# A change to a kernel

A Trainium2 kernel in raw Bass. Each change is traced through the code before it is run; then its result is given, and at the end why.

## The inputs

From the reference program:

~~~python
D_MODEL = 1024
BATCH = 1
SEQ = 512
DEPTH = 2
HEAD_DIM = 64
N_HEADS_A = D_MODEL // (2 * HEAD_DIM)
N_KV_GROUPS = 2
HEADS_PER_GROUP = N_HEADS_A // N_KV_GROUPS
A_WIDTH = N_HEADS_A * HEAD_DIM
KV_WIDTH = N_KV_GROUPS * HEAD_DIM
ROPE_DIM = HEAD_DIM // 4
ROPE_THETA = 500000.0
CMP_BLOCK = 32
CMP_STRIDE = 16
CMP_HIDDEN = 2 * HEAD_DIM
SEL_BLOCK = 64
SEL_TOPK = 16
WINDOW = 512
Q_CHUNK = 128
N_BRANCH = 3
CONV_WIDTH = 3
B_WIDTH = D_MODEL - A_WIDTH
P_IN = A_WIDTH + 6 * KV_WIDTH + N_BRANCH * N_HEADS_A + 3 * B_WIDTH
POOL_WINDOWS = (2, 4, 8, 16)
POOL_GROUP = D_MODEL // len(POOL_WINDOWS)
D_FF = 2816
N_EVEN = (DEPTH + 1) // 2
N_ODD = DEPTH // 2
EPS = 1e-6
NEG = -1e30
kernel_name = 'hybrid_nsa_shortconv_pool_macaron'
_drawn_inputs = setup_inputs
def setup_inputs(seed: int = 0) -> dict:
    key = jax.random.key(seed)
    ks = jax.random.split(key, 20)
    f32 = jnp.float32
    def nrm(k, shape, fan_in):
        return jax.random.normal(k, shape, f32) * (fan_in ** -0.5)
    def gain(k, shape):
        return 1.0 + 0.02 * jax.random.normal(k, shape, f32)
    x = jax.random.normal(ks[0], (BATCH, SEQ, D_MODEL), f32)
    positions = jnp.broadcast_to(jnp.arange(SEQ, dtype=jnp.int32), (BATCH, SEQ))
    return {
        'x': x,
        'positions': positions,
        'ffn_norm': gain(ks[1], (DEPTH, 2, D_MODEL)),
        'ffn_w_gate': nrm(ks[2], (DEPTH, 2, D_MODEL, D_FF), D_MODEL),
        'ffn_w_up': nrm(ks[3], (DEPTH, 2, D_MODEL, D_FF), D_MODEL),
        'ffn_w_down': nrm(ks[4], (DEPTH, 2, D_FF, D_MODEL), D_FF),
        'mix_norm': gain(ks[5], (DEPTH, D_MODEL)),
        'hyb_w_in': nrm(ks[6], (N_EVEN, D_MODEL, P_IN), D_MODEL),
        'hyb_q_norm': gain(ks[7], (N_EVEN, HEAD_DIM)),
        'hyb_k_norm': gain(ks[8], (N_EVEN, N_BRANCH, HEAD_DIM)),
        'hyb_cmp_pos': 0.02 * jax.random.normal(ks[9], (N_EVEN, 2, CMP_BLOCK, HEAD_DIM), f32),
        'hyb_cmp_w1': nrm(ks[10], (N_EVEN, 2, CMP_BLOCK * HEAD_DIM, CMP_HIDDEN), CMP_BLOCK * HEAD_DIM),
        'hyb_cmp_w2': nrm(ks[11], (N_EVEN, 2, CMP_HIDDEN, HEAD_DIM), CMP_HIDDEN),
        'hyb_conv_w': nrm(ks[12], (N_EVEN, CONV_WIDTH, B_WIDTH), CONV_WIDTH),
        'hyb_w_out': nrm(ks[13], (N_EVEN, A_WIDTH + B_WIDTH, D_MODEL), A_WIDTH + B_WIDTH),
        'pool_w': nrm(ks[14], (N_ODD, len(POOL_WINDOWS), POOL_GROUP, POOL_GROUP), POOL_GROUP),
        'pool_scale': 0.5 + 0.05 * jax.random.normal(ks[15], (N_ODD, D_MODEL), f32),
    }
def setup_inputs(seed=0):
    import zlib
    import numpy as np
    out = dict(_drawn_inputs(seed))
    spreads = {}
    factors = {'ffn_norm': 3.444,
     'hyb_q_norm': 8.0,
     'hyb_k_norm': 8.0,
     'hyb_cmp_pos': 8.0,
     'pool_scale': 8.0}
    for name, (base, spread) in spreads.items():
        noise = np.random.default_rng([zlib.crc32(name.encode()), seed]).standard_normal(out[name].shape)
        drawn = base * np.exp(spread * noise) if base else spread * noise
        out[name] = jnp.asarray(drawn.astype(out[name].dtype))
    for name, factor in factors.items():
        out[name] = (out[name] * factor).astype(out[name].dtype)
    return out
~~~

## The kernel

This version passes the check below. Parts that the changes do not touch are left out, as marked.

~~~python
from contextlib import ExitStack
import numpy as np
import concourse.bass as bass
from concourse import mybir
F32 = mybir.dt.float32
F32R = mybir.dt.float32r
BF16 = mybir.dt.bfloat16
I32 = mybir.dt.int32
ALU = mybir.AluOpType
ACT = mybir.ActivationFunctionType
AX_X = mybir.AxisListType.X
P = 128
T = 512
D = 1024
KD = D // P
# ... lines 16 to 18 left out
DH = 64
# ... lines 20 to 22 left out
NCP = 32
EPS = 1e-6
# ... lines 25 to 43 left out
for ffn in range(4):
# ... lines 45 to 55 left out
def tile_order(version):
    return [*range(LATE, KD), *range(LATE)] if version == 2 else [*range(KD)]
STATS = ["x0", "x1", "ks", "kw", "q0", "q1", "q2", "kc", "q3", "x2", "x3", "x4", "x5"]
AUX = ["rows", "pos", "rot_ks", "rot_kw", "t_vs", "t_vw", "t_gates", "rot_q0", "rot_q1", "rot_q2", "w2", "rot_kc",
       "t_vc", "rot_q3"]
R_FFN, R_MIX, R_PSC, R_CONV, R_QN, R_KN, R_POS, N_ROWS = 0, 32, 48, 56, 68, 69, 72, 104
# ... lines 62 to 67 left out
def shape_constants():
# ... lines 69 to 72 left out
    c[:, C_BLK:C_BLK + P] = (r[:, None] // DH == r[None, :] // DH)
    for d in range(P):
        if d % DH < 8:
            c[d + 8, C_ROT + d] = -1.0
        elif d % DH < 16:
            c[d - 8, C_ROT + d] = 1.0
        if d % DH < 16:
# ... lines 80 to 98 left out
def at_least(eng, sem, value):
    if isinstance(value, int) and value <= 0:
        return
    eng.wait_ge(sem, value)
def build(nc, A, out):
    with ExitStack() as ctx:
        def sb(name, shape, dt=F32, where=ctx):
            return where.enter_context(nc.sbuf_tensor(name, shape, dt))
        def sem(name):
            return ctx.enter_context(nc.semaphore(name))
        consts = sb("consts", [P, N_CONST])
        ident_b = sb("ident_b", [P, P], BF16)
        mask_b = sb("mask_b", [P, P + NQ * NCP], BF16)
        cols = sb("cols", [P, N_ROWS])
        x_t = sb("x_t", [P, KD * T])
        xg_hi = sb("xg_hi", [P, KD * T], F32R)
        xg_lo = sb("xg_lo", [P, KD * T], F32R)
        raw = sb("raw", [P, 4, KH2 * P])
        w_hi = sb("w_hi", [P, 2, KH2 * P], F32R)
        w_lo = sb("w_lo", [P, 2, KH2 * P], F32R)
        work = sb("work", [P, 2, T])
        work2 = sb("work2", [P, T])
        sq = sb("sq", [P, T])
        ss = sb("ss", [P, T])
        ms = sb("ms", [P, T])
        rstd = sb("rstd", [P, T])
        cos_t = sb("cos_t", [P, TE])
        sin_t = sb("sin_t", [P, TE])
# ... lines 127 to 133 stand in the diff
            pos_i = sb("pos_i", [1, T], I32, once)
            pos_f = sb("pos_f", [1, T], F32, once)
        with ExitStack() as ffn_ctx:
            act_hi = sb("act_hi", [P, KF * T], F32R, ffn_ctx)
            act_lo = sb("act_lo", [P, KF * T], F32R, ffn_ctx)
        with ExitStack() as mix_ctx:
            def mb(name, shape, dt=F32):
                return sb(name, shape, dt, mix_ctx)
# ... lines 142 to 159 left out
            hid = mb("hid", [P, 2, 2, DH])
            hid_hi = mb("hid_hi", [P, 2, DH], F32R)
            hid_lo = mb("hid_lo", [P, 2, DH], F32R)
            kcv = mb("kcv", [P, 2, DH])
            kcm = mb("kcm", [P, 2, DH])
# ... lines 165 to 168 left out
        with ExitStack() as pool_ctx:
            h_pad = sb("h_pad", [P, KD, TE], F32, pool_ctx)
            sum_a = sb("sum_a", [P, 2, TE], F32, pool_ctx)
            sum_b = sb("sum_b", [P, 2, TE], F32, pool_ctx)
            diff = sb("diff", [P, 2, 2 * T], F32, pool_ctx)
        ps_s = ctx.enter_context(nc.psum_tensor("ps_s", [P, 4, T], F32))
        ps_y = ctx.enter_context(nc.psum_tensor("ps_y", [P, 2, T], F32))
        ps_stat = ctx.enter_context(nc.psum_tensor("ps_stat", [P, T], F32))
# ... lines 177 to 192 left out
        ss_step = sem("ss_step")
        stat_done = sem("stat_done")
        ms_ready = sem("ms_ready")
        root_ready = sem("root_ready")
# ... lines 197 to 205 left out
        pool_step = sem("pool_step")
# ... lines 207 to 219 left out
        gained = sem("gained")
# ... lines 221 to 277 left out
        def head_tiles(name):
            return STATS.index(name) - STATS.index("ks") + 1
# ... lines 280 to 287 left out
        def _(sp):
            for q in range(NQ):
                sp.dma_start(x_in[:, q, :], A["x"][0, q * P:(q + 1) * P, :]).then_inc(x_landed[q], 16)
            def load(n, i, *parts):
                at_least(sp, lo_ready, n - 3 + 4 * i)
                for dst, src in parts:
                    sp.dma_start(dst, src).then_inc(raw_landed[n % 4], 16)
# ... lines 295 to 321 left out
            with sp.Fori(0, 4) as i:
                for u, col in enumerate((COL_Q, COL_U, COL_GC, COL_GB)):
                    n = U_LOOP + u
                    if u == 0:
                        load(n, i, *((slot(n)[:, :, g * DH:(g + 1) * DH],
                                      blocks_of(w_in[:, bass.ds(i * DH + g * 4 * DH, DH)])) for g in range(2)))
# ... lines 328 to 330 left out
            for d in range(KD):
                n = U_OUT + d
                w = w_out[:, d * P:(d + 1) * P]
                load(n, 0, *((slot(n)[g * DH:(g + 1) * DH, 0:4, :],
                              w[g * 4 * DH:(g + 1) * 4 * DH, :].rearrange("(j p) f -> p j f", p=DH)) for g in range(2)),
# ... lines 336 to 349 left out
        def _(pe):
            mm = nc.tensor.matmul
            def three(bank, hi, lo, x_hi, x_lo, first, last, **kw):
                mm(bank, hi, x_hi, start=first, stop=False, **kw)
                mm(bank, hi, x_lo, start=False, stop=False, **kw)
                return mm(bank, lo, x_hi, start=False, stop=last, **kw)
            def stat(index, weights, source, cols_=T):
                at_least(pe, ms_ready, index)
                mm(ps_stat[:, 0:cols_], weights, source, start=True, stop=True).then_inc(stat_done, 1)
            def unit(n, i, bank, x_hi, x_lo, k0=0, first=True, last=True, version=None):
                pe.wait_ge(lo_ready, n + 1 + 4 * i)
                order = range(BLOCKS[n]) if version is None else tile_order(version)
                for place, k in enumerate(order):
                    if version is not None:
                        pe.wait_ge(xg_lo_ready, KD * XG_OF[version] + place + 1)
# ... lines 365 to 368 left out
            def up(ffn, version, i, peeled):
                for u in range(4):
                    n, f = U_FFN[ffn] + u, 2 * i + u // 2
                    at_least(pe, up_scaled if u % 2 else gate_scaled, KF * ffn + f - 1)
                    fresh = peeled and u == 0
                    unit(n, i, ps_s[:, (u % 2) * 2 + u // 2, :], xg_hi, xg_lo,
                         version=version if fresh else None)
                    if fresh:
                        pe.wait_ge(ss_step, KD * (version + 1))
                        stat(STATS.index(f"x{version}"), ones, ss[:, :])
            def down(ffn, version_out, i):
                for u in range(4):
                    n, d, h = U_FFN[ffn] + 2 * KF + u, 2 * i + u // 2, u % 2
                    if h == 0:
                        pe.wait_ge(x_ready, KD * version_out + d - 1)
                    pe.wait_ge(act_lo_ready, KF * ffn + (h + 1) * KH2)
                    unit(n, i, ps_y[:, u // 2, :], act_hi, act_lo, k0=h * KH2, first=(h == 0), last=(h == 1))
            def run_ffn(ffn, version, version_out):
                up(ffn, version, 0, True)
                with pe.Fori(1, KF // 2) as i:
                    up(ffn, version, i, False)
                with pe.Fori(0, KD // 2) as i:
                    down(ffn, version_out, i)
# ... lines 392 to 396 left out
            for d in range(KD):
                at_least(pe, x_ready, d - 1)
# ... lines 399 to 404 left out
            run_ffn(0, 0, 1)
            def project(n, i, p, **kw):
                at_least(pe, proj_scaled, p - 3 + 4 * i)
                unit(n, i, ps_s[:, p % 4, :], xg_hi, xg_lo, **kw)
            def aux_start(name, i=0):
                pe.wait_ge(aux_free, AUX.index(name) + i)
            def head_stat(name, tile, i=0):
                pe.wait_ge(head_sq, head_tiles(name) + i)
                pe.wait_ge(ms_ready, STATS.index(name) + i)
                mm(ps_stat[:, :], block_ones, tile, start=True, stop=True).then_inc(stat_done, 1)
            def rotate(name, slot_, i=0):
                aux_start("rot_" + name, i)
                pe.wait_ge(gained, head_tiles(name) + i)
# ... lines 418 to 439 left out
            project(U_MIX, 0, 0, version=1)
            pe.wait_ge(ss_step, KD * 2)
            stat(STATS.index("x1"), ones, ss[:, :])
            project(U_MIX + 1, 0, 1)
            project(U_MIX + 2, 0, 2)
            head_stat("ks", sq[:, :])
            project(U_MIX + 3, 0, 3)
            head_stat("kw", sq[:, :])
            rotate("ks", 0)
            project(U_MIX + 4, 0, 4)
            rotate("kw", 1)
# ... lines 451 to 457 left out
            def project_four(b, i, extra=None):
                for u in range(4):
# ... lines 460 to 462 left out
                    if u == 1:
                        head_stat("q3" if b else "q0", sq[:, :], i)
                        if extra:
                            extra[1]()
                    if u == 2:
                        if extra:
                            extra[2]()
                        rotate("q3" if b else "q0", 0, i)
# ... lines 471 to 479 left out
            def kc_stat():
                pe.wait_ge(head_sq, head_tiles("kc"))
                pe.wait_ge(ms_ready, STATS.index("kc"))
                mm(ps_stat[:, 0:2 * NCP], block_ones, kcm[:, 0, :], start=True, stop=True).then_inc(stat_done, 1)
            def kc_rotate():
                aux_start("rot_kc")
                pe.wait_ge(gained, head_tiles("kc"))
                mm(ps_aux[:, 0:2 * NCP], rot, kcv[:, 0, :], start=True, stop=True).then_inc(aux_done, 1)
            def vc_turn():
                aux_start("t_vc")
                for g in range(2):
                    t = nc.tensor.transpose(ps_aux[0:NCP, g * DH:(g + 1) * DH], kcv[0:DH, 1, g * NCP:(g + 1) * NCP],
                                            ident[0:DH, 0:DH])
                t.then_inc(aux_done, 1)
            project_four(3, 0, (kc_stat, kc_rotate, vc_turn))
            def scores(j, s):
                j, s = j + s // 8, s % 8
                g, c = s // 4, s % 4
                width = (c + 1) * P
                pe.wait_ge(qp_lo_ready, 2 * j + g + 1)
                at_least(pe, exp_done, 8 * j + s - 1)
                query = q_parts[:, g, c * P:(c + 1) * P]
                for br in range(2):
                    bank = ps_s[:, 2 * (s % 2) + br, :]
                    mm(bank[:, 0:width], query, k_hi[:, br, g, 0:width], start=True, stop=False)
                    mm(bank[:, c * P:width], ident_b[:, :], mask_b[:, 0:P], start=False, stop=False)
                    last_mm = mm(bank[:, 0:width], query, k_lo[:, br, g, 0:width], start=False, stop=True)
                last_mm.then_inc(qk_done, 1)
            def scores_c(j, g):
# ... lines 509 to 511 left out
                for c in range(NQ):
                    bank = ps_stat[:, c * NCP:(c + 1) * NCP]
# ... lines 514 to 518 left out
            def turn_c(j, g):
                pe.wait_ge(c_p_scaled, 2 * j + g + 1)
                for c in range(NQ):
                    t = nc.tensor.transpose(ps_stat[0:NCP, c * P:(c + 1) * P], prob_c[:, c, :], ident)
# ... lines 523 to 563 left out
            pe.wait_ge(ms_ready, STATS.index("q3") + 1)
# ... lines 565 to 587 left out
            run_ffn(1, 2, 3)
            run_ffn(2, 3, 4)
            pe.wait_ge(ss_step, KD * 5)
            stat(STATS.index("x4"), ones, ss[:, :])
# ... lines 592 to 602 left out
            run_ffn(3, 5, 6)
            for d in range(KD):
                pe.wait_ge(x_ready, KD * 6 + d + 1)
                at_least(pe, out_copied, d - 1)
# ... lines 607 to 611 left out
        def _(act):
            def copy(dst, src):
                return nc.scalar.copy(dst, src)
            def split(n, i=0):
                at_least(act, unit_done, n - 1 + 4 * i)
                act.wait_ge(raw_landed[n % 4], landed_by(n) + 16 * DMAS[n] * i)
                copy(w_hi[:, n % 2, 0:BLOCKS[n] * P], raw[:, n % 4, 0:BLOCKS[n] * P]).then_inc(hi_ready, 1)
            def pool_x(g):
                for o in range(2):
                    take_x(5, 2 * g + o, R_FFN + 24)
            def xg_high(d, gain):
                nc.scalar.activation(tile_of(xg_hi, d), tile_of(x_t, d), ACT.Copy,
                                     scale=cols[:, bass.ds(gain + d, 1)]).then_inc(xg_hi_ready, 1)
            def take_x(version, d, gain):
                at_least(act, ss_step, KD * version + d)
                act.wait_ge(x_ready, KD * version + d + 1)
# ... lines 628 to 633 stand in the diff
                    split(U_FFN[ffn] + 4 * b + u + 2, i)
                    if u % 2 == 0:
                        act.wait_ge(gate_scaled, KF * ffn + f + 1)
                        nc.scalar.activation(work[:, u // 2, :], work[:, u // 2, :], ACT.Silu).then_inc(silu_ready, 1)
                    else:
                        act.wait_ge(a_ready, KF * ffn + f + 1)
                        copy(tile_of(act_hi, f), work[:, u // 2, :]).then_inc(act_hi_ready, 1)
            def down(ffn, version_out, gain, b, i, last=False):
                for u in range(4):
                    d = 2 * (b + i) + u // 2
                    n = U_FFN[ffn] + 2 * KF + 4 * b + u + 2
                    if n < U_END:
# ... lines 646 to 652 stand in the diff
                up(ffn, KF // 2 - 1, 0)
                if ffn == 0:
                    rope_tables()
                with act.Fori(0, KD // 2 - 1) as i:
                    down(ffn, version_out, gain, 0, i)
                down(ffn, version_out, gain, KD // 2 - 1, 0)
            def rope_tables():
                act.wait_ge(turn_ready, 1)
# ... lines 661 to 663 left out
                nc.scalar.activation(cos_t[:, 0:T], turns, ACT.Sin, scale=-1.0,
                                     bias=half[:, :]).then_inc(trig_ready, 1)
            act.dma_start(rows[R_FFN:R_MIX, :], A["ffn_norm"].rearrange("l h (k p) -> (l h k) p", p=P)).then_inc(rows_landed, 16)
            act.dma_start(rows[R_MIX:R_PSC, :], A["mix_norm"].rearrange("l (k p) -> (l k) p", p=P)).then_inc(rows_landed, 16)
            act.dma_start(rows[R_PSC:R_CONV, :], A["pool_scale"].rearrange("l (k p) -> (l k) p", p=P)).then_inc(rows_landed, 16)
            act.dma_start(rows[R_CONV:R_QN, :], A["hyb_conv_w"].rearrange("l i (k p) -> (l i k) p", p=P)).then_inc(rows_landed, 16)
            for g in range(2):
                act.dma_start(rows[R_QN:R_KN, g * DH:(g + 1) * DH], A["hyb_q_norm"]).then_inc(rows_landed, 16)
                act.dma_start(rows[R_KN:R_POS, g * DH:(g + 1) * DH], A["hyb_k_norm"][0]).then_inc(rows_landed, 16)
            act.dma_start(rows[R_POS:N_ROWS, :], A["hyb_cmp_pos"].rearrange("l c (j e) d -> (l c j) (e d)", e=2)).then_inc(rows_landed, 16)
            act.dma_start(consts[:, :], A["consts"]).then_inc(const_landed, 16)
            act.dma_start(pos_i[:, :], A["positions"]).then_inc(pos_landed, 16)
            for g in range(2):
                act.dma_start(w2_raw[:, :, g, :], A["hyb_cmp_w2"][0].rearrange("c h d -> h c d")).then_inc(w2_landed, 16)
            act.wait_ge(const_landed, 16)
            copy(ident_b[:, :], ident).then_inc(consts_cast, 1)
            copy(mask_b[:, :], consts[:, C_MASK:C_CMASK + NQ * NCP]).then_inc(consts_cast, 1)
            act.wait_ge(aux_free, 1)
            for d in range(KD):
# ... lines 683 to 689 stand in the diff
            def split_keys(br):
                act.wait_ge(rope_ready, head_tiles("ks") + br)
                for g in range(2):
                    for h in range(2):
                        last = copy(k_hi[h * DH:(h + 1) * DH, br, g, :], work[g * DH:(g + 1) * DH, br, :])
                last.then_inc(k_hi_ready, 1)
            def split_values(br):
                act.wait_ge(aux_done, AUX.index("t_vs") + br + 1)
# ... lines 698 to 701 left out
            def tanh(c):
                act.wait_ge(gelu_in, c + 1)
                nc.scalar.activation(hid[:, 1, c, :], hid[:, 1, c, :], ACT.Tanh, scale=0.7978845608028654).then_inc(gelu_tanh, 1)
# ... lines 705 to 707 left out
            def kc_square():
                square_in = kcv[:, 0, :]
                act.wait_ge(aux_free, AUX.index("w2") + 1)
                nc.scalar.activation(kcm[:, 0, :], square_in, ACT.Square).then_inc(head_sq, 1)
            def kc_split():
                act.wait_ge(rope_ready, head_tiles("kc"))
                for g in range(2):
                    last = copy(kc_hi[:, g, :], kcv[:, 0, g * NCP:(g + 1) * NCP])
                last.then_inc(kc_hi_ready, 1)
# ... lines 717 to 731 stand in the diff
            split_keys(1)
            split_blocks(0)
            split(U_W1 + 1)
            split_values(0)
            split_blocks(1)
            split(U_W1 + 2)
            split_values(1)
            split(U_W1 + 3)
            act.wait_ge(aux_done, AUX.index("t_gates") + 1)
            nc.scalar.activation(gate[:, 0, :], ps_aux[:, 0:NQ * 24], ACT.Exp, scale=-1.0).then_inc(gate_exp, 1)
            tanh(0)
            split_hidden(0)
            split(U_LOOP)
            split(U_LOOP + 1)
            tanh(1)
            split_hidden(1)
            def project_four(b, i):
                for u in range(4):
# ... lines 750 to 757 stand in the diff
                        act.wait_ge(ob_ready, b + i + 1)
                        copy(tile_of(ob_hi, b + i), work2[:, :]).then_inc(ob_hi_ready, 1)
            with act.Fori(0, 3) as i:
                project_four(0, i)
            kc_square()
            project_four(3, 0)
            def split_query(j, g):
                act.wait_ge(rope_ready, head_tiles("q3"))
                at_least(act, qk_done, 8 * j - 4 + 4 * g)
                rows_ = slice(g * DH, (g + 1) * DH)
                copy(q_parts[rows_, g, :], qf[rows_, bass.ds(j * T, T)]).then_inc(qp_hi_ready, 1)
            def exps(j, s):
                j, s = j + s // 8, s % 8
                c = s % 4
                width = (c + 1) * P
                act.wait_ge(negmax_ready, 8 * j + s + 1)
                for br in range(2):
                    last = nc.scalar.activation(prob[:, s % 2, br * T:br * T + width], ps_s[:, 2 * (s % 2) + br, 0:width],
                                                ACT.Exp, bias=small[:, s % 2, br:br + 1], scale=DH ** -0.5,
                                                accum_out=small[:, s % 2, 2 + br:3 + br])
                last.then_inc(exp_done, 1)
            def exps_c(j, g):
                act.wait_ge(c_negmax_ready, 2 * j + g + 1)
                for c in range(NQ):
                    last = nc.scalar.activation(prob_c[:, c, :], ps_stat[:, c * NCP:(c + 1) * NCP], ACT.Exp,
                                                bias=small_c[:, 0, c:c + 1], scale=DH ** -0.5,
                                                accum_out=small_c[:, 1, c:c + 1])
                last.then_inc(c_exp_done, 1)
            def split_c(j, g):
                act.wait_ge(c_pt_done, 2 * j + g + 1)
                copy(ptc[:, 0, :], ps_stat[0:NCP, :]).then_inc(c_pt_hi_ready, 1)
# ... lines 789 to 795 left out
            def split_output(j, pair):
                act.wait_ge(pv_done, 4 * j + pair + 1)
                g, c = pair // 2, pair % 2
                rows_ = slice(g * DH, (g + 1) * DH)
# ... lines 800 to 819 left out
            exps(0, 0)
            exps_c(0, 0)
            with act.Fori(0, 3) as j:
                attend(j, False)
            attend(3, True)
            for d in range(KD):
                split(U_OUT + d + 2)
                take_x(2, d, R_FFN + 8 if d >= LATE else None)
# ... lines 828 to 835 stand in the diff
                if g:
                    split(U_POOL + g + 1)
# ... lines 838 to 844 stand in the diff
            stt = nc.vector.scalar_tensor_tensor
            ts = nc.vector.tensor_scalar
            steps = [0]
            def then(ins):
                steps[0] += 1
                ins.then_inc(dve_step, 1)
                dve.wait_ge(dve_step, steps[0])
            def split(n, i=0):
                dve.wait_ge(hi_ready, n + 1 + 4 * i)
# ... lines 854 to 864 stand in the diff
                stt(tile_of(xg_lo, d), tile_of(x_t, d), cols[:, bass.ds(gain + d, 1)], f32(tile_of(xg_hi, d)),
                    ALU.mult, ALU.subtract).then_inc(xg_lo_ready, 1)
            def up(ffn, version, b, i):
                for u in range(4):
                    n, f = U_FFN[ffn] + 4 * b + u, 2 * (b + i) + u // 2
                    split(n + 2, i)
                    dve.wait_ge(unit_done, n + 1 + 4 * i)
                    dve.wait_ge(root_ready, STATS.index(f"x{version}") + 1)
                    if u % 2 == 0:
                        tt(work[:, u // 2, :], ps_s[:, u // 2, :], rstd[:, :], ALU.mult).then_inc(gate_scaled, 1)
                    else:
                        a = work[:, u // 2, :]
                        tt(work2[:, :], ps_s[:, 2 + u // 2, :], rstd[:, :], ALU.mult).then_inc(up_scaled, 1)
                        dve.wait_ge(silu_ready, KF * ffn + f + 1)
                        dve.wait_ge(up_scaled, KF * ffn + f + 1)
                        tt(a, a, work2[:, :], ALU.mult).then_inc(a_ready, 1)
                        dve.wait_ge(act_hi_ready, KF * ffn + f + 1)
                        tt(tile_of(act_lo, f), a, f32(tile_of(act_hi, f)), ALU.subtract).then_inc(act_lo_ready, 1)
            def down(ffn, version_out, gain, b, i):
                for u in range(4):
                    n, d = U_FFN[ffn] + 2 * KF + 4 * b + u, 2 * (b + i) + u // 2
                    if n + 2 < U_END:
                        split(n + 2, i)
                    if u % 2:
                        dve.wait_ge(unit_done, n + 1 + 4 * i)
                        stt(tile_of(x_t, d), ps_y[:, u // 2, :], 0.5, tile_of(x_t, d), ALU.mult,
                            ALU.add).then_inc(x_ready, 1)
# ... lines 892 to 904 stand in the diff
            dve.wait_ge(pos_landed, 16)
            nc.vector.tensor_copy(pos_f[:, :], pos_i[:, :]).then_inc(pos_ready, 1)
            for d in range(KD):
                dve.wait_ge(x_turned, d + 1)
                nc.vector.tensor_copy(tile_of(x_t, d), ps_y[:, d % 2, :]).then_inc(x_ready, 1)
                if d:
                    xg_low(0, d - 1, R_FFN)
            xg_low(0, KD - 1, R_FFN)
# ... lines 913 to 915 left out
            ts(ang, ps_aux[:, :], freq, None, ALU.mult).then_inc(aux_free, 1)
            run_ffn(0, 0, 1, R_MIX)
            def scaled(n, p, dst, src_rows=slice(0, P), i=0):
                dve.wait_ge(unit_done, n + 1 + 4 * i)
                tt(dst, ps_s[src_rows, p % 4, :], rstd[src_rows, :], ALU.mult).then_inc(proj_scaled, 1)
            def gain_and_norm(name, gain, dst, cols_=T, i=0):
                dve.wait_ge(root_ready, STATS.index(name) + 1 + i)
                stt(dst, dst, cols[:, gain:gain + 1], ss[:, 0:cols_], ALU.mult, ALU.mult).then_inc(gained, 1)
            def rope(name, dst, i=0):
                dve.wait_ge(aux_done, AUX.index("rot_" + name) + 1 + i)
                dve.wait_ge(m1_ready, head_tiles(name) + i)
                tt(dst, ps_aux[:, :], sin_t[:, 0:T], ALU.mult).then_inc(aux_free, 1)
                dve.wait_ge(aux_free, AUX.index("rot_" + name) + 1 + i)
                tt(dst, dst, m1[:, :], ALU.add).then_inc(rope_ready, 1)
            def keys_low(br):
                dve.wait_ge(k_hi_ready, br + 1)
                for g in range(2):
                    rows_ = slice(g * DH, (g + 1) * DH)
                    for h in range(2):
                        last = tt(k_lo[h * DH:(h + 1) * DH, br, g, :], work[rows_, br, :], f32(k_hi[rows_, br, g, :]),
# ... lines 936 to 940 left out
            def pairs_of(n, p, c):
                dve.wait_ge(unit_done, n + 1)
                e = prob[:, c, :].rearrange("p (g t) -> p g t", g=2)
                for g in range(2):
                    rows_ = slice(g * DH, (g + 1) * DH)
                    tt(e[0:DH, g, 0:T], ps_s[rows_, p % 4, :], rstd[rows_, :], ALU.mult).then_inc(pair_step, 1)
                    last = tt(e[DH:P, g, 0:T - 1], ps_s[rows_, p % 4, 1:T], rstd[rows_, 1:T], ALU.mult)
# ... lines 948 to 950 left out
            def blocks(c):
# ... lines 952 to 954 left out
                dst = qf[:, c * 2 * T:(c + 1) * 2 * T].rearrange("p (j g n) -> p g j n", g=2, n=NCP)
                for g in range(2):
                    for a in range(2):
                        at = R_POS + 16 * c + 8 * a
                        tt(dst[:, g, 8 * a:8 * a + 8, :], e[:, g, :, a:a + NCP, 0],
                           cols[:, at:at + 8].unsqueeze(2).to_broadcast([P, 8, NCP]), ALU.add).then_inc(blk_step, 1)
# ... lines 961 to 964 left out
            def gelu_argument(c):
# ... lines 966 to 968 left out
                tt(x, ps_s[:, p % 4, 0:2 * NCP], ones[:, 0:2 * NCP], ALU.mult).then_inc(proj_scaled, 1)
                dve.wait_ge(proj_scaled, p + 1)
                then(tt(arg, x, x, ALU.mult))
                then(ts(arg, arg, 0.044715, 1.0, ALU.mult, ALU.add))
                tt(arg, arg, x, ALU.mult).then_inc(gelu_in, 1)
            def gelu_result(c):
                x, arg = hid[:, 0, c, :], hid[:, 1, c, :]
                dve.wait_ge(gelu_tanh, c + 1)
                then(stt(arg, arg, 1.0, x, ALU.add, ALU.mult))
# ... lines 978 to 996 stand in the diff
            rope("ks", work[:, 0, :])
            scaled(U_MIX + 4, 4, vt[:, :])
            blocks(0)
            split(U_W1)
            rope("kw", work[:, 1, :])
            dve.wait_ge(aux_done, AUX.index("t_vs") + 1)
            scaled(U_MIX + 5, 5, vt[:, :])
# ... lines 1004 to 1006 left out
            dve.wait_ge(aux_done, AUX.index("t_vw") + 1)
# ... lines 1008 to 1016 left out
            ts(gates_in, gate[:, 0, :], 1.0, None, ALU.add).then_inc(aux_free, 1)
            dve.wait_ge(aux_free, AUX.index("t_gates") + 1)
            then(nc.vector.reciprocal(gates_in, gates_in))
            cmp_gates = gate[:, 1, 0:24].rearrange("p (h b) -> p h b", b=3)[:, :, 0]
            then(ts(cmp_gates, cmp_gates, consts[:, C_VALID:C_VALID + 1], None, ALU.mult))
# ... lines 1022 to 1031 left out
            def project_four(b, i, extra=None):
                j = b + i
                name = "q3" if b else "q0"
                v, y = work[:, 1, :], vt[:, :]
                def conv_w(k):
                    return cols[:, bass.ds(R_CONV + 4 * k + j, 1)]
                for u in range(4):
                    n, p = U_LOOP + 4 * b + u, 9 + 4 * b + u
                    split(n + 2, i)
                    if u == 0:
# ... lines 1042 to 1048 stand in the diff
                        dve.wait_ge(proj_scaled, p + 1 + 4 * i)
                        tt(v, work2[:, :], y, ALU.mult).then_inc(conv_step, 1)
                        dve.wait_ge(conv_step, 4 * b + 1 + 4 * i)
                        ts(y, v, conv_w(2), None, ALU.mult).then_inc(conv_step, 1)
                        dve.wait_ge(conv_step, 4 * b + 2 + 4 * i)
                        stt(y[:, 1:T], v[:, 0:T - 1], conv_w(1), y[:, 1:T], ALU.mult, ALU.add).then_inc(conv_step, 1)
                        dve.wait_ge(conv_step, 4 * b + 3 + 4 * i)
                        stt(y[:, 2:T], v[:, 0:T - 2], conv_w(0), y[:, 2:T], ALU.mult, ALU.add).then_inc(conv_step, 1)
                    if u == 3:
# ... lines 1058 to 1060 left out
                        tt(work2[:, :], work2[:, :], y, ALU.mult).then_inc(ob_ready, 1)
                        rope(name, tile_of(qf, j), i)
                        dve.wait_ge(ob_hi_ready, j + 1)
                        tt(tile_of(ob_lo, j), work2[:, :], f32(tile_of(ob_hi, j)), ALU.subtract).then_inc(ob_lo_ready, 1)
                    if extra and u in extra:
                        extra[u]()
            with dve.Fori(0, 3) as i:
                project_four(0, i)
            def compressed():
                dve.wait_ge(aux_done, AUX.index("w2") + 1)
# ... lines 1071 to 1077 stand in the diff
                dve.wait_ge(m1_ready, head_tiles("kc"))
                kc = kcv[:, 0, :]
                for g in range(2):
                    part = slice(g * NCP, (g + 1) * NCP)
                    s_at = sin_t[:, :].rearrange("p (n e) -> p n e", e=16)[:, 1:NCP + 1, 15]
                    last = tt(kc[:, part], ps_aux[:, part], s_at, ALU.mult)
                    if g == 0:
                        last.then_inc(dve_step, 1)
# ... lines 1086 to 1088 left out
                dve.wait_ge(aux_free, AUX.index("rot_kc") + 1)
                tt(kc, kc, kcm[:, 1, :], ALU.add).then_inc(rope_ready, 1)
# ... lines 1091 to 1098 left out
            def query_low(j, g):
                dve.wait_ge(qp_hi_ready, 2 * j + g + 1)
                rows_, other = slice(g * DH, (g + 1) * DH), slice((1 - g) * DH, (2 - g) * DH)
                tt(q_parts[other, g, :], qf[rows_, bass.ds(j * T, T)], f32(q_parts[rows_, g, :]),
                   ALU.subtract).then_inc(qp_lo_ready, 1)
            def maxima(j, s):
                j, s = j + s // 8, s % 8
                width = (s % 4 + 1) * P
                m = small[:, s % 2, :]
                dve.wait_ge(qk_done, 8 * j + s + 1)
                nc.vector.reduce_max(m[:, 8:10], ps_s[:, 2 * (s % 2):2 * (s % 2) + 2, 0:width], AX_X).then_inc(max_step, 1)
                dve.wait_ge(max_step, 8 * j + s + 1)
                ts(m[:, 0:2], m[:, 8:10], -DH ** -0.5, None, ALU.mult).then_inc(negmax_ready, 1)
            def maxima_c(j, g):
                dve.wait_ge(c_qk_done, 2 * j + g + 1)
                nc.vector.reduce_max(small_c[:, 4, :], ps_stat[:, 0:NQ * NCP].rearrange("p (c n) -> p c n", n=NCP),
                                     AX_X).then_inc(c_max_step, 1)
                dve.wait_ge(c_max_step, 2 * j + g + 1)
                ts(small_c[:, 0, :], small_c[:, 4, :], -DH ** -0.5, None, ALU.mult).then_inc(c_negmax_ready, 1)
            def scales_c(j, g):
                dve.wait_ge(c_exp_done, 2 * j + g + 1)
                nc.vector.reciprocal(small_c[:, 2, :], small_c[:, 1, :]).then_inc(c_sum_step, 1)
                dve.wait_ge(c_sum_step, 2 * j + g + 1)
                gates_c = gate[:, 1, :].rearrange("p (c x) -> p c x", c=NQ)[:, :, bass.ds(j * 3 + g * 12, 1)]
                tt(small_c[:, 3, :].unsqueeze(2), small_c[:, 2, :].unsqueeze(2), gates_c, ALU.mult).then_inc(c_scale_ready, 1)
            def probs_c_low(j, g):
                dve.wait_ge(c_pt_hi_ready, 2 * j + g + 1)
                tt(ptc[:, 1, :], ps_stat[0:NCP, :], f32(ptc[:, 0, :]), ALU.subtract).then_inc(c_pt_lo_ready, 1)
            def scales(j, s):
# ... lines 1128 to 1130 left out
                nc.vector.reciprocal(m[:, 4:6], m[:, 2:4]).then_inc(sum_step, 1)
                dve.wait_ge(sum_step, 8 * j + s + 1)
                tt(m[:, 6:8], m[:, 4:6], gate[:, 1, bass.ds(j * 3 + c * 24 + g * 12 + 1, 2)], ALU.mult).then_inc(scale_ready, 1)
# ... lines 1134 to 1140 left out
            def output_low(j, pair):
                dve.wait_ge(o_hi_ready, 4 * j + pair + 1)
                g, c = pair // 2, pair % 2
                rows_, at = slice(g * DH, (g + 1) * DH), bass.ds(j * T + c * 2 * P, 2 * P)
# ... lines 1145 to 1173 left out
            for d in range(KD):
                split(U_OUT + d + 2)
                dve.wait_ge(unit_done, U_OUT + d + 1)
                tt(tile_of(x_t, d), ps_y[:, d % 2, :], tile_of(x_t, d), ALU.add).then_inc(x_ready, 1)
                if d >= LATE:
                    xg_low(2, d, R_FFN + 8)
            for d in range(LATE):
                xg_low(2, d, R_FFN + 8)
            run_ffn(1, 2, 3, R_FFN + 16)
            run_ffn(2, 3, 4, None)
            def pool_input(g):
                for k in range(2):
                    d = 2 * g + k
                    last = stt(h_pad[:, d, 16:TE], tile_of(x_t, d), cols[:, R_MIX + KD + d:R_MIX + KD + d + 1], rstd[:, :],
                               ALU.mult, ALU.mult)
                then(last)
                h = h_pad[:, 2 * g:2 * g + 2, :]
                src, bufs = h, [sum_a, sum_b]
                for level in range(g + 1):
                    dst = bufs[level % 2]
                    back = 1 << level
                    then(tt(dst[:, :, 16:TE], src[:, :, 16:TE], src[:, :, 16 - back:TE - back], ALU.add))
                    src = dst
                then(tt(src[:, :, 16:32], src[:, :, 16:32],
                        consts[:, C_POOL + 16 * g:C_POOL + 16 * g + 16].unsqueeze(1).to_broadcast([P, 2, 16]), ALU.mult))
                if g >= 2:
                    dve.wait_ge(diff_hi_ready, g - 1)
                stt(diff[:, g % 2, :].rearrange("p (k t) -> p k t", k=2), src[:, :, 16:TE], 1.0 / (2 << g), h[:, :, 16:TE],
                    ALU.mult, ALU.subtract).then_inc(diff_ready, 1)
            def pool_x(g):
                dve.wait_ge(unit_done, U_POOL + g + 1)
                for o in range(2):
                    d = 2 * g + o
# ... lines 1207 to 1213 stand in the diff
                pool_input(g)
                dve.wait_ge(diff_hi_ready, g + 1)
                tt(xg_lo[:, 2 * g * T:(2 * g + 2) * T], diff[:, g % 2, :], f32(xg_hi[:, 2 * g * T:(2 * g + 2) * T]),
                   ALU.subtract).then_inc(diff_lo_ready, 1)
                if g:
                    split(U_POOL + g + 1)
                    pool_x(g - 1)
            split(U_POOL + 5)
            pool_x(3)
            run_ffn(3, 5, 6, None)
# ... lines 1224 to 1226 left out
                    dve.wait_ge(out_stored[d % 2], 16 * (d // 2))
                nc.vector.tensor_copy(work[:, d % 2, :], ps_s[:, d % 2, :]).then_inc(out_copied, 1)
        @block.gpsimd
        def _(pool):
            tt = nc.gpsimd.tensor_tensor
            ts = nc.gpsimd.tensor_scalar
            steps = [0]
            def then(ins):
# ... lines 1235 to 1243 stand in the diff
                    if d == 0:
                        at_least(pool, stat_done, STATS.index(f"x{version}"))
                        nc.gpsimd.tensor_copy(ss[:, :], sq[:, :]).then_inc(ss_step, 1)
                    else:
                        pool.wait_ge(ss_step, KD * version + d)
                        tt(ss[:, :], ss[:, :], sq[:, :], ALU.add).then_inc(ss_step, 1)
            def cosine(name, slot_, i=0):
# ... lines 1251 to 1261 stand in the diff
                then(ts(turns, turns, ROUND, None, ALU.subtract))
                for part in PI_PARTS:
                    then(ts(step_, turns, part * many, None, ALU.mult))
                    then(tt(ang, ang, step_, ALU.subtract))
# ... lines 1266 to 1287 stand in the diff
                    width = (s % 4 + 1) * P
                    if s in (0, 4):
                        pool.wait_ge(c_scale_ready, 2 * j + s // 4 + 1)
                        tt(prob_c[:, :, :], prob_c[:, :, :], small_c[:, 3, :].unsqueeze(2).to_broadcast([P, NQ, NCP]),
                           ALU.mult).then_inc(c_p_scaled, 1)
                    pool.wait_ge(scale_ready, 8 * j + s + 1)
                    for br in range(2):
                        part = prob[:, s % 2, br * T:br * T + width]
                        last = tt(part, part, small[:, s % 2, 6 + br:7 + br].to_broadcast([P, width]), ALU.mult)
# ... lines 1297 to 1308 stand in the diff
    import concourse.bacc as bacc
    from concourse.bass_utils import run_bass_kernel_spmd as run
    nc = bacc.Bacc("TRN2", target_bir_lowering=False, num_devices=1)
    arrays, aps = {}, {}
    for name in _INS + ["consts"]:
        a = shape_constants() if name == "consts" else np.ascontiguousarray(inputs[name])
        arrays[f"in_{name}"] = a
        aps[name] = nc.dram_tensor(f"in_{name}", a.shape, mybir.dt.from_np(a.dtype), kind="ExternalInput").ap()
    out = nc.dram_tensor("out_0", (1, T, D), F32, kind="ExternalOutput").ap()
    build(nc, aps, out)
    return run(nc, [arrays], core_ids=[0]).results[0]["out_0"]
~~~

## The check

Each version is built for the chip and then run in the instruction-level simulator with its race detector on. The run must end, and the outputs must be finite and agree with the reference within bounds. A version can fail by a data race, a semaphore race, a deadlock, NaN or inf, wrong values, a read of memory that it has not written, or a refusal by the build. The simulator fills memory that was never written with NaN and refuses most reads of bytes that still belong to an earlier tile. The race detector takes semaphore waits and drains, with what follows from them, as order. Queue order serves between TensorE's matmuls and transposes, except in the row-tile case below; on another engine it does not order a compute instruction's write after an earlier compute instruction's read, whatever the distance. It also counts as data races, when nothing orders them, two engines on one PSUM bank and 32-partition quadrant, reads included; two matmuls from different row tiles of one tiling mode into one bank and quadrant; and two Pool instructions in which different Q7 cores both read or both write the same 16 partitions, the cores being counted from each operand's start partition. A wait on an engine's compute instruction covers its earlier compute instructions. Most reads of SBUF or PSUM bytes last written under another tensor's name are refused, padding included.

## Change 1, to the kernel above

~~~diff
--- before.py
+++ after.py
@@ -127,7 +127,7 @@
         w2_raw = sb("w2_raw", [P, 2, 2, DH])
         half = sb("half", [P, 1])
         ang, turns, step_ = sin_t[:, 0:T], cos_t[:, 0:T], ss[:, :]
-        minus_half = sb("minus_half", [P, 1])
+        eps_col = sb("eps_col", [P, 1])
         with ExitStack() as once:
             rows = sb("rows", [N_ROWS, P], F32, once)
             x_in = sb("x_in", [P, NQ, D], F32, once)
@@ -628,6 +628,12 @@
                 if gain is not None:
                     xg_high(d, gain)
                 nc.scalar.activation(sq[:, :], tile_of(x_t, d), ACT.Square).then_inc(sq_ready, 1)
+            def root(name, width, cols_=T, i=0):
+                index = STATS.index(name) + i
+                act.wait_ge(stat_done, index + 1)
+                at_least(act, root_ready, index)
+                nc.scalar.activation(ms[:, 0:cols_], ps_stat[:, 0:cols_], ACT.Sqrt, scale=1.0 / width,
+                                     bias=eps_col[:, :]).then_inc(ms_ready, 1)
             def up(ffn, b, i):
                 for u in range(4):
                     f = 2 * (b + i) + u // 2
@@ -646,7 +652,8 @@
                         split(n, i)
                     if u % 2 and version_out < 6:
                         take_x(version_out, d, gain)
-            def run_ffn(ffn, version_out, gain):
+            def run_ffn(ffn, version, version_out, gain):
+                root(f"x{version}", D)
                 nc.scalar.preload_act_table(ACT.Silu)
                 with act.Fori(0, KF // 2 - 1) as i:
                     up(ffn, 0, i)
@@ -683,7 +690,7 @@
                 take_x(0, d, R_FFN)
             split(0)
             split(1)
-            run_ffn(0, 1, R_MIX)
+            run_ffn(0, 0, 1, R_MIX)
             def square(name, dst, src, i=0):
                 act.wait_ge(stat_done, STATS.index(name) + i)
                 nc.scalar.activation(dst, src, ACT.Square).then_inc(head_sq, 1)
@@ -717,15 +724,18 @@
                 act.wait_ge(aux_done, AUX.index("t_vc") + 1)
                 copy(vc_hi[:, :], ps_aux[0:NCP, 0:P]).then_inc(v_hi_ready, 1)
             split(U_MIX + 2)
+            root("x1", D)
             act.wait_ge(proj_scaled, 1)
             square("ks", sq[:, :], work[:, 0, :])
             split(U_MIX + 3)
             split(U_MIX + 4)
+            root("ks", DH)
             act.wait_ge(proj_scaled, 2)
             square("kw", sq[:, :], work[:, 1, :])
             act.wait_ge(w2_landed, 32)
             copy(w2_hi[:, :, :], w2_raw[:, :, :, :].rearrange("p c g d -> p c (g d)")).then_inc(w2_hi_ready, 1)
             split(U_MIX + 5)
+            root("kw", DH)
             split(U_MIX + 6)
             split_keys(0)
             split(U_W1)
@@ -750,8 +760,12 @@
                     n = U_LOOP + 4 * b + u
                     split(n + 2, i)
                     if u == 0:
+                        if b:
+                            root("kc", DH, 2 * NCP)
                         act.wait_ge(proj_scaled, 10 + 4 * b + 4 * i)
                         square("q3" if b else "q0", sq[:, :], work[:, 0, :], i)
+                    if u == 1:
+                        root("q3" if b else "q0", DH, i=i)
                     if u == 2 and b:
                         kc_split()
                     if u == 3:
@@ -828,8 +842,9 @@
             act.wait_ge(unit_done, U_OUT + KD)
             for d in range(LATE):
                 xg_high(d, R_FFN + 8)
-            run_ffn(1, 3, R_FFN + 16)
-            run_ffn(2, 4, None)
+            run_ffn(1, 2, 3, R_FFN + 16)
+            run_ffn(2, 3, 4, None)
+            root("x4", D)
             for g in range(4):
                 act.wait_ge(diff_ready, g + 1)
                 copy(xg_hi[:, 2 * g * T:(2 * g + 2) * T], diff[:, g % 2, :]).then_inc(diff_hi_ready, 1)
@@ -838,7 +853,7 @@
                     pool_x(g - 1)
             split(U_POOL + 5)
             pool_x(3)
-            run_ffn(3, 6, None)
+            run_ffn(3, 5, 6, None)
         @block.vector
         def _(dve):
             tt = nc.vector.tensor_tensor
@@ -854,11 +869,9 @@
                 size = BLOCKS[n] * P
                 tt(w_lo[:, n % 2, 0:size], raw[:, n % 4, 0:size], f32(w_hi[:, n % 2, 0:size]),
                    ALU.subtract).then_inc(lo_ready, 1)
-            def mean_square(name, width, cols_=T, i=0):
-                index = STATS.index(name) + i
-                dve.wait_ge(stat_done, index + 1)
-                at_least(dve, root_ready, index)
-                ts(ms[:, 0:cols_], ps_stat[:, 0:cols_], 1.0 / width, EPS, ALU.mult, ALU.add).then_inc(ms_ready, 1)
+            def invert(name, dst, cols_=T, i=0):
+                dve.wait_ge(ms_ready, STATS.index(name) + i + 1)
+                nc.vector.reciprocal(dst, ms[:, 0:cols_]).then_inc(root_ready, 1)
             def xg_low(version, d, gain):
                 place = (d - LATE) % KD if version == 2 else d
                 dve.wait_ge(xg_hi_ready, KD * XG_OF[version] + place + 1)
@@ -892,13 +905,14 @@
                         if gain is not None:
                             xg_low(version_out, d, gain)
             def run_ffn(ffn, version, version_out, gain):
-                mean_square(f"x{version}", D)
+                invert(f"x{version}", rstd[:, :])
                 with dve.Fori(0, KF // 2 - 1) as i:
                     up(ffn, version, 0, i)
                 up(ffn, version, KF // 2 - 1, 0)
                 with dve.Fori(0, KD // 2 - 1) as i:
                     down(ffn, version_out, gain, 0, i)
                 down(ffn, version_out, gain, KD // 2 - 1, 0)
+            nc.vector.memset(eps_col[:, :], EPS)
             then(nc.vector.memset(half[:, :], float(np.pi / 2)))
             dve.wait_ge(aux_done, 1)
             nc.vector.tensor_copy(cols[:, :], ps_aux[:, 0:N_ROWS]).then_inc(aux_free, 1)
@@ -978,19 +992,19 @@
                 ts(x, arg, 0.5, None, ALU.mult).then_inc(hid_ready, 1)
                 dve.wait_ge(hid_hi_ready, c + 1)
                 tt(hid_lo[:, c, :], x, f32(hid_hi[:, c, :]), ALU.subtract).then_inc(hid_lo_ready, 1)
-            mean_square("x1", D)
             split(U_MIX + 2)
+            invert("x1", rstd[:, :])
             dve.wait_ge(root_ready, STATS.index("x1") + 1)
             scaled(U_MIX, 0, work[:, 0, :])
             split(U_MIX + 3)
             scaled(U_MIX + 1, 1, work[:, 1, :])
             split(U_MIX + 4)
-            mean_square("ks", DH)
+            invert("ks", ss[:, :])
             gain_and_norm("ks", R_KN + 1, work[:, 0, :])
             dve.wait_ge(mix_zeroed, 1)
             pairs_of(U_MIX + 2, 2, 0)
             split(U_MIX + 5)
-            mean_square("kw", DH)
+            invert("kw", ss[:, :])
             gain_and_norm("kw", R_KN + 2, work[:, 1, :])
             pairs_of(U_MIX + 3, 3, 1)
             split(U_MIX + 6)
@@ -1042,7 +1056,7 @@
                         scaled(n, p, work[:, 0, :], i=i)
                     if u == 1:
                         scaled(n, p, y, i=i)
-                        mean_square(name, DH, i=i)
+                        invert(name, ss[:, :], i=i)
                         gain_and_norm(name, R_QN, work[:, 0, :], i=i)
                     if u == 2:
                         scaled(n, p, work2[:, :], i=i)
@@ -1071,7 +1085,7 @@
                 tt(kcv[:, :, :].rearrange("p a b -> p (a b)"), ps_aux[:, 0:4 * NCP], ones[:, :],
                    ALU.mult).then_inc(aux_free, 1)
             def kc_norm():
-                mean_square("kc", DH, 2 * NCP)
+                invert("kc", ss[:, 0:2 * NCP], 2 * NCP)
                 gain_and_norm("kc", R_KN, kcv[:, 0, :], 2 * NCP)
             def kc_rope():
                 dve.wait_ge(aux_done, AUX.index("rot_kc") + 1)
@@ -1207,7 +1221,7 @@
                     stt(tile_of(x_t, d), ps_y[:, o, :], cols[:, R_PSC + d:R_PSC + d + 1], tile_of(x_t, d), ALU.mult,
                         ALU.add).then_inc(x_ready, 1)
                     xg_low(5, d, R_FFN + 24)
-            mean_square("x4", D)
+            invert("x4", rstd[:, :])
             dve.wait_ge(root_ready, STATS.index("x4") + 1)
             dve.wait_ge(pool_zeroed, 1)
             for g in range(4):
@@ -1235,9 +1249,6 @@
                 steps[0] += 1
                 ins.then_inc(pool_step, 1)
                 pool.wait_ge(pool_step, steps[0])
-            def root(name, dst, cols_=T, i=0):
-                pool.wait_ge(ms_ready, STATS.index(name) + 1 + i)
-                tt(dst, ms[:, 0:cols_], minus_half[:, 0:1].to_broadcast([P, cols_]), ALU.pow).then_inc(root_ready, 1)
             def sums(version):
                 for d in range(KD):
                     pool.wait_ge(sq_ready, KD * version + d + 1)
@@ -1251,11 +1262,9 @@
                 pool.wait_ge(gained, head_tiles(name) + i)
                 at_least(pool, rope_ready, head_tiles(name) - 1 + i)
                 tt(m1[:, :], work[:, slot_, :], cos_t[:, 0:T], ALU.mult).then_inc(m1_ready, 1)
-            then(nc.gpsimd.memset(minus_half[:, :], -0.5))
             nc.gpsimd.memset(sin_t[:, T:TE], 0.0)
             then(nc.gpsimd.memset(cos_t[:, T:TE], 0.0))
             sums(0)
-            root("x0", rstd[:, :])
             pool.wait_ge(aux_free, 2)
             for many in (1024.0, 1.0):
                 then(ts(turns, ang, 1.0 / (2 * np.pi * many), ROUND, ALU.mult, ALU.add))
@@ -1266,22 +1275,17 @@
             ts(ang, ang, 3.1415925, -3.1415925, ALU.min, ALU.max).then_inc(turn_ready, 1)
             sums(1)
             nc.gpsimd.memset(prob[:, :, :].rearrange("p c (g t) -> p c g t", g=2)[:, :, :, T - 1:TE], 0.0).then_inc(mix_zeroed, 1)
-            root("x1", rstd[:, :])
             pool.wait_ge(trig_ready, 3)
             for slot_, name in enumerate(("ks", "kw")):
-                root(name, ss[:, :])
                 cosine(name, slot_)
             with pool.Fori(0, 3) as i:
-                root("q0", ss[:, :], i=i)
                 cosine("q0", 0, i)
-            root("kc", ss[:, 0:2 * NCP], 2 * NCP)
             pool.wait_ge(gained, head_tiles("kc"))
             for g in range(2):
                 part = slice(g * NCP, (g + 1) * NCP)
                 c_at = cos_t[:, :].rearrange("p (n e) -> p n e", e=16)[:, 1:NCP + 1, 15]
                 last = tt(kcm[:, 1, part], kcv[:, 0, part], c_at, ALU.mult)
             last.then_inc(m1_ready, 1)
-            root("q3", ss[:, :])
             cosine("q3", 0)
             with pool.Fori(0, 4) as j:
                 for s in range(8):
@@ -1297,12 +1301,10 @@
                     last.then_inc(p_scaled, 1)
             for version in (2, 3, 4):
                 sums(version)
-                root(f"x{version}", rstd[:, :])
             for pad in (h_pad, sum_a, sum_b):
                 last = nc.gpsimd.memset(pad[:, :, 0:16], 0.0)
             last.then_inc(pool_zeroed, 1)
             sums(5)
-            root("x5", rstd[:, :])
 _INS = ["x", "positions", "ffn_norm", "ffn_w_gate", "ffn_w_up", "ffn_w_down", "mix_norm", "hyb_w_in", "hyb_q_norm",
         "hyb_k_norm", "hyb_cmp_pos", "hyb_cmp_w1", "hyb_cmp_w2", "hyb_conv_w", "hyb_w_out", "pool_w", "pool_scale"]
 def kernel(**inputs):
~~~

### Trace

1. The hunks, in order.
- `minus_half` becomes `eps_col` [P, 1]. The context line holds `ang, turns, step_ = sin_t[:, 0:T], cos_t[:, 0:T], ss[:, :]`.
- ACT gains `root`: a Sqrt from `ps_stat` into `ms`, bias `eps_col`, increment `ms_ready`.
- ACT `run_ffn` takes `version` and calls `root` first. Further calls are placed for x1, ks, kw, kc, q0/q3 and x4.
- DVE `mean_square` becomes `invert`: a reciprocal of `ms` into `rstd` or `ss`, increment `root_ready`. All its call sites change, and a memset of `eps_col` is added.
- Pool loses `root` with all its calls, and the `minus_half` memset.

2. `eps_col`: who writes it before ACT reads it? `nc.vector.memset(eps_col[:, :], EPS)` carries no increment. The next DVE instruction is `then(nc.vector.memset(half...))`, whose own wait on `dve_step` 1 covers the earlier memset. DVE then increments `aux_free` with the copy to `cols`, and ACT does `act.wait_ge(aux_free, 1)` before `take_x`. The first Sqrt is later still. Ordered.

3. Operand legality. The Sqrt reads 512 fp32 of one PSUM bank, writes SBUF, and takes a [P, 1] fp32 bias. The reciprocal is SBUF to SBUF. The Trainium skill's page on ScalarE lists Sqrt and advises a VectorE reciprocal after it in place of Rsqrt. Nothing for the build to refuse here.

4. `ms` reuse. ACT writes `ms` for index k after `at_least(act, root_ready, index)`; `root_ready` = k means that the reciprocal of index k-1 has finished reading. For x0 the bound is 0 and nobody has read. `invert` waits `ms_ready` ≥ k+1. PE rewrites `ps_stat` for index k after `ms_ready` ≥ k, now an ACT read. Both directions are closed by those two waits.

5. The removed Pool block took a wait away: `pool.wait_ge(ms_ready, STATS.index(name) + 1 + i)`. For x0 that was `ms_ready` ≥ 1, hence after `stat_done` 1, hence after the PE matmul `stat(STATS.index("x0"), ones, ss[:, :])` had read `ss`. What does Pool do to `ss` next?

6. Pool now runs `sums(0)`, ending with `ss_step` = 8 when `ss` holds the sums over the eight tiles of the squares of x0. Then comes `pool.wait_ge(aux_free, 2)`, then `then(ts(turns, ang, ...))`, `then(ts(turns, turns, ROUND, ...))`, and for each part `then(ts(step_, turns, part * many, None, ALU.mult))`. `step_` is `ss[:, :]`, so this overwrites all 128 by 512 words of the sums.

7. Does `aux_free` 2 stand after the x0 matmul? Its increments are the DVE copy into `cols` (1) and `ts(ang, ps_aux[:, :], freq, None, ALU.mult)` (2). Both precede DVE's `run_ffn(0, 0, 1, R_MIX)`. On PE the x0 stat is inside `run_ffn(0, 0, 1)`, in `up(ffn, version, 0, True)` at u = 0. It follows the whole `unit(n, i, ...)` of eight K-blocks and `pe.wait_ge(ss_step, 8)`. So `aux_free` 2 does not depend on the stat.

8. Do the `then` waits help? They wait on `pool_step`, which only Pool raises. Between `sums(0)` and the write to `step_` no printed wait concerns `stat_done`, `ms_ready` or `root_ready`. The guard `at_least(pool, stat_done, STATS.index(f"x{version}"))` is in `sums(1)`, for the value 1, but that comes after the rope range reduction. The write to `ss` and PE's read of `ss` are therefore unordered: after `ss_step` 8 both may go. No other engine's chain forces the stat first.

9. How certain is it? PE waits `ss_step` 8 and then reads; Pool, after the same eighth increment, does two short `ts` steps and overwrites. If PE is late behind unit 0, it reads rope steps instead of sums, so rstd of x0 would be wrong as well. The race holds by absence of order on any schedule.

10. A second place, on DVE: `invert("ks", ss[:, :])`, then `gain_and_norm("ks", ...)` reads `ss` and increments `gained` to 1, then `invert("kw", ss[:, :])` writes `ss`. Formerly Pool's `cosine("ks", 0)` waited `gained` before the kw root. Now the kw reciprocal waits `ms_ready` ≥ 4, from ACT after `stat_done` 4 and `root_ready` 3. `root_ready` 3 is the ks reciprocal itself, before the read. On PE `head_stat("kw")` precedes `rotate("ks", 0)`, so `gained` is not in the chain. `square("kw")` waits `proj_scaled` 2, which is earlier.

11. In between on DVE are the wait on `mix_zeroed` 1, which Pool raises after `sums(1)`, `pairs_of(U_MIX + 2, 2, 0)`, whose tail is left out, and `split(U_MIX + 5)`, whose `hi_ready` comes from ACT after unit U_MIX+3, with no link to the read. On the printed lines this write after read on one DVE queue is also unordered. A wait on `pair_step` in the left-out tail could close it, so this one is only a suspicion.

12. Other `ss` and `rstd` writes. Before `invert` for q0, rope("ks") waits its own `aux_free` increment, which covers the kw read. `sums(2)` follows `cosine("q3", 0)`, which waits `gained`. `rstd` for x1 follows DVE's wait on the last `up_scaled`; for x5 the reads are inside `then(last)`. These close.

13. Waiting order for a hang. ACT at root("x1") needs PE's stat after project U_MIX, whose weights were split in the last `down`. Root("ks") needs `head_sq` 1 and unit U_MIX+2, whose low part is DVE's `split(U_MIX + 2)`, placed before `invert("x1")`. Root("kw") needs `lo_ready` U_MIX+4, given by `split(U_MIX + 3)`. Root("q0") at u = 1 follows ACT's own square at u = 0. No cycle among the printed waits; the placement of `kc_norm` is in left-out lines.

14. Weighing. The first fault met is Pool's write to `step_`, the same bytes as `ss`, against PE's x0 statistic read, left without order by the removal of `root("x0", ...)`. It needs no unseen line and comes before the kw question. The forecast is a data race on `ss`; wrong values could follow from it, but the detector should speak first.

Verdict before the run: it fails with a data race (chance of passing: 3 in 100).

### Result

The version failed with a data race.

~~~text
RaceCondition: Single-core race (core 0)
WRITE(ss) without proper synchronization with prior op READ(ss) which is PE instruction #59, but this WRITE is only synchronized with PE instructions through #34.
Prior Instruction I-646 :  PE Matmult wait:S[ss_step]>=8 out=[dt.float32@ps_stat_set:[[512, 128], [1, 512]]] in=[dt.float32@ss_set:[[512, 128], [1, 512]], dt.float32@consts_set+128:[[834, 128], [1, 128]]] start_tensor_calc=True stop_tensor_calc=True tile_size=(128, 128) tile_position=(0, 0)  update:S[stat_done]++1
Current Instruction I-6580 :  PL TensorScalarPtr wait:S[pool_step]>=3 out=[dt.float32@ss_set:[[512, 128], [1, 512]]] in=[dt.float32@cos_t_set:[[528, 128], [1, 512]], 6432] op0=AluOpType.mult reverse0=False op1=AluOpType.bypass reverse1=False apply_transpose=False is_tensor_scalar_addr=False is_scalar_tensor_tensor=False is_tensor_tensor_scan=False negate_second_output=False  update:S[pool_step]++1
~~~

## Trying a fix

Steps 5 to 8 found it: PE instruction #59, waiting `ss_step` 8, reads `ss`; Pool's `step_` write, waiting only `pool_step` 3, is ordered through #34. Pool needs `stat_done` 1. Step 10's DVE slip, likely repeated from kc to q3, needs a wait on `gained`.

~~~diff
--- before.py
+++ after.py
@@ -936,4 +936,5 @@
                 dve.wait_ge(root_ready, STATS.index(name) + 1 + i)
                 stt(dst, dst, cols[:, gain:gain + 1], ss[:, 0:cols_], ALU.mult, ALU.mult).then_inc(gained, 1)
+                dve.wait_ge(gained, head_tiles(name) + i)
             def rope(name, dst, i=0):
                 dve.wait_ge(aux_done, AUX.index("rot_" + name) + 1 + i)
@@ -1266,4 +1267,5 @@
             then(nc.gpsimd.memset(cos_t[:, T:TE], 0.0))
             sums(0)
+            pool.wait_ge(stat_done, STATS.index("x0") + 1)
             pool.wait_ge(aux_free, 2)
             for many in (1024.0, 1.0):
~~~

`stat_done` 1 puts PE's read before the rope steps, and that matmul needs only `sums(0)` from Pool, so no cycle arises. DVE raises `gained` to exactly `head_tiles(name) + i`, in the loop as well, so its wait must end and closes every later `invert` into `ss`. No memory is added. The remaining risk is a second fault in left-out lines, such as the place of `kc_norm`, or an order that the old Pool root carried; it looks small. Chance of passing: 86 in 100.

The patched version passed the check.

The run confirms a passing pair; it was not run on a chip, and neither hunk was tested alone. Pool's wait cures the named fault by ordering the rope steps after the statistic, as the removed Pool root had done. The wait on `gained` makes DVE finish each read of `ss` before its next instruction. That kw and q3 needed it is unproven: the q3 case guessed at where `kc_norm` is called, left out.

## Why change 1 failed

The deciding rule is the stated check: only waits, drains and what follows from them order two engines. Before the change, Pool's `root("x0", rstd[:, :])` stood between `sums(0)` and the rope steps. It waited `ms_ready` 1, raised after DVE had waited `stat_done` 1. The Trainium skill's architecture page calls unsynced access to one memory a real hazard, so a chip could sum rope steps into x0's scale.

The trace in hindsight. Steps 5 to 8 decided it, by the true cause. Step 3 is false in "a VectorE reciprocal after it": the skill page on ScalarE puts the reciprocal first, followed by a Sqrt ACTIVATE. The second suspicion, in steps 10 and 11, rested partly on the left-out tail of `pairs_of`. The message leaves it open, and the patched version guards it without showing that it was needed. Step 13's absence of a hang rested on left-out lines; the patched version, with the same roots, ended its run.

To carry over. When a block moves to another engine, list the waits that leave the old engine with it, and check each later read or write there, under every alias of the buffer, against the accesses those waits had covered.
